# A change to a kernel

A Trainium2 kernel in raw Bass for eight cores. Each change is traced through the code before it is run; then its result is given, and at the end why.

## The inputs

From the reference program:

~~~python
D_MODEL = 2048
BATCH = 4
SEQ = 2048
DEPTH = 1
D_MIX = D_MODEL
ATTN_WIDTH = D_MIX // 2
GMLP_WIDTH = D_MIX - ATTN_WIDTH
ATTN_HEAD_DIM = 128
N_ATTN_HEADS = ATTN_WIDTH // ATTN_HEAD_DIM
DIFF_HALF = ATTN_HEAD_DIM // 2
ROPE_DIM = DIFF_HALF // 4
ROPE_THETA = 500000.0
N_GMLP_HEADS = 8
GMLP_HEAD_DIM = GMLP_WIDTH // N_GMLP_HEADS
CHUNK = 128
Q_BLOCK = 128
QK_WIDTH = N_ATTN_HEADS * 2 * DIFF_HALF
IN_WIDTH = 2 * QK_WIDTH + ATTN_WIDTH + 2 * GMLP_WIDTH
D_FF = 5632
CONV_WIDTH = 3
PLE_DIM = 256
EPS = 1e-6
kernel_name = "hybrid_diffattn_gmlp_convffn_encoder"
def setup_inputs(seed: int = 0) -> dict:
    key = jax.random.key(seed)
    ks = jax.random.split(key, 24)
    f32 = jnp.float32
    nrm = lambda k, shape, s: jax.random.normal(k, shape, f32) * s
    gain = lambda k, shape: 1.0 + 0.05 * jax.random.normal(k, shape, f32)
    L = DEPTH
    x = jax.random.normal(ks[0], (BATCH, SEQ, D_MODEL), f32)
    p = jax.random.normal(ks[1], (DEPTH, BATCH, SEQ, PLE_DIM), f32)
    positions = jnp.broadcast_to(jnp.arange(SEQ, dtype=jnp.int32), (BATCH, SEQ))
    return {
        "x": x,
        "p": p,
        "positions": positions,
        "g_mix": gain(ks[2], (L, D_MODEL)),
        "w_in": nrm(ks[3], (L, D_MODEL, IN_WIDTH), D_MODEL ** -0.5),
        "lambda_q1": nrm(ks[4], (L, DIFF_HALF), 0.1),
        "lambda_k1": nrm(ks[5], (L, DIFF_HALF), 0.1),
        "lambda_q2": nrm(ks[6], (L, DIFF_HALF), 0.1),
        "lambda_k2": nrm(ks[7], (L, DIFF_HALF), 0.1),
        "g_subln": gain(ks[8], (L, ATTN_HEAD_DIM)),
        "gmlp_ln_g": gain(ks[9], (L, GMLP_WIDTH)),
        "gmlp_ln_b": nrm(ks[10], (L, GMLP_WIDTH), 0.02),
        "w_spatial": nrm(ks[11], (L, N_GMLP_HEADS, CHUNK, CHUNK), CHUNK ** -0.5),
        "b_spatial": gain(ks[12], (L, N_GMLP_HEADS, CHUNK)),
        "w_out": nrm(ks[13], (L, D_MIX, D_MODEL), D_MIX ** -0.5),
        "g_ffn": gain(ks[14], (L, D_MODEL)),
        "w_up": nrm(ks[15], (L, D_MODEL, 2 * D_FF), D_MODEL ** -0.5),
        "conv_w": nrm(ks[16], (L, CONV_WIDTH, 2 * D_FF), CONV_WIDTH ** -0.5),
        "conv_b": nrm(ks[17], (L, 2 * D_FF), 0.02),
        "w_down": nrm(ks[18], (L, D_FF, D_MODEL), D_FF ** -0.5),
        "g_ple": gain(ks[19], (L, D_MODEL)),
        "w_ple_gate": nrm(ks[20], (L, D_MODEL, D_MODEL), D_MODEL ** -0.5),
        "w_ple_up": nrm(ks[21], (L, PLE_DIM, D_MODEL), PLE_DIM ** -0.5),
        "g_final": gain(ks[22], (D_MODEL,)),
    }
~~~

## The kernel

This version passes the check below. Parts that the changes do not touch are left out, as marked.

~~~python
import itertools
import math
import types
from contextlib import ExitStack
import numpy as np
import concourse.bass as bass
import concourse.mybir as mybir
from concourse.bass_utils import run_bass_kernel_spmd
F32 = mybir.dt.float32
BF16 = mybir.dt.bfloat16
I32 = mybir.dt.int32
AF = mybir.ActivationFunctionType
# ... lines 13 to 15 left out
S = 2048
NOWN = 1024
DFF = 5632
EPS = 1e-6
# ... lines 20 to 31 left out
class Reg:
    __slots__ = ("w", "r", "name")
    def __init__(self, name=""):
        self.w = None
        self.r = {}
        self.name = name
class DSem:
    def __init__(self, sem):
        self.sem = sem
        self.cnt = 0
class Eng:
    def __init__(self, name):
        self.name = name
        self.items = []
        self.sem = None
        self.cnt = 0
# ... lines 48 to 50 left out
class Plan:
    def __init__(self, sems):
        self.pool = list(sems)
# ... lines 54 to 57 left out
    def new_dsem(self):
        d = DSem(self.newsem())
        self.dsems.append(d)
        return d
    def _waits(self, e, reads, writes):
        deps = {}
        def add(tok):
            if tok is None:
                return
            sem, val = tok
            k = id(sem)
            if k in deps:
                if deps[k][1] < val:
                    deps[k] = (sem, val)
            else:
                deps[k] = (sem, val)
# ... lines 74 to 80 left out
        for k, (sem, val) in deps.items():
# ... lines 82 to 86 left out
            waits.append((sem, val))
# ... lines 88 to 97 left out
    def op(self, en, fn, reads=(), writes=(), inc=True):
        e = self.E[en]
        if e.sem is None or (e.cnt >= EPOCH and not e.pending):
            e.sem = self.newsem()
            e.owned.add(id(e.sem))
            e.cnt = 0
        waits = self._waits(e, reads, writes)
        tok = (e.sem, e.cnt + 1)
        e.items.append((waits, _freeze(fn), ("inc", e.sem) if inc else None))
        if inc:
            e.cnt += 1
            e.pending = False
        else:
            e.pending = True
        self._mark(tok, reads, writes)
    def dma(self, en, fn, dsem, reads=(), writes=(), after=()):
        e = self.E[en]
        waits = self._waits(e, reads, list(writes) + list(after))
        dsem.cnt += 16
        tok = (dsem.sem, dsem.cnt)
        e.items.append((waits, _freeze(fn), ("dma", dsem.sem)))
        self._mark(tok, reads, writes)
    def inherit(self, new, olds):
        for o in olds:
            for tok in ([o.w] if o.w else []) + list(o.r.values()):
                k = id(tok[0])
                if k not in new.r or new.r[k][1] < tok[1]:
                    new.r[k] = tok
    def barrier(self, engines=("pe", "act", "dve", "pool", "sp")):
        toks = []
        for n, e in self.E.items():
            assert not e.pending
            if e.sem is not None and e.cnt > 0:
                toks.append((e.sem, e.cnt))
        for d in self.dsems:
            if d.cnt > 0:
                toks.append((d.sem, d.cnt))
        for n in engines:
            e = self.E[n]
            waits = []
            for sem, val in toks:
                k = id(sem)
# ... lines 140 to 144 left out
                waits.append((sem, val))
            if waits:
                e.items.append((waits, None, None))
    def replay(self, en, eng):
        for waits, fn, post in self.E[en].items:
            for sem, val in waits:
                eng.wait_ge(sem, val)
# ... lines 152 to 157 left out
NB = 342
BLK = ((0, 342), (342, 342), (684, 342))
NT = 1026
def build_nc():
    nc = bass.Bass("TRN2", target_bir_lowering=False, dynamic_dma_scratch_size=4096)
    def din(name, shape, dt=F32):
        return nc.dram_tensor(name, list(shape), dt, kind="ExternalInput").ap()
    xo_d = din("xo", [2, 8, 128, 1024])
    xa_d = din("xa", [2, 8, 128, 1024])
    xh_d = din("xh", [2, 128, 1024])
# ... lines 168 to 182 left out
    wo_d = din("wo", [16, 128, 2048])
# ... lines 184 to 187 left out
    y_d = nc.dram_tensor("y", [16, 128, NOWN], F32, kind="ExternalOutput").ap()
    TOTAL = 225000 // 4
    with ExitStack() as es:
        big = es.enter_context(nc.sbuf_tensor("big", [128, TOTAL], F32))
        ps = es.enter_context(nc.psum_tensor("ps", [128, 8, 512], F32))
        sems = [es.enter_context(nc.semaphore("s%d" % i)) for i in range(100)]
        P = Plan(sems)
        off = [0]
        def carve(nbytes):
            o = off[0]
            off[0] += (nbytes + 31) // 32 * 32
            assert off[0] <= TOTAL * 4, off[0]
            return o
        def V(o, dt, *dims):
            n = 1
            for d_ in dims:
                n *= d_
            assert o % 4 == 0
            if dt == F32 or dt == I32:
                ap = big[:, o // 4:o // 4 + n]
                if dt == I32:
                    ap = ap.bitcast(I32)
            else:
                ap = big[:, o // 4:o // 4 + (n + 1) // 2].bitcast(BF16)
                if n % 2:
                    ap = ap[:, 0:n]
            if len(dims) == 2:
                ap = ap.rearrange("p (a b) -> p a b", a=dims[0])
            elif len(dims) == 3:
                ap = ap.rearrange("p (a b c) -> p a b c", a=dims[0], b=dims[1])
            return ap
        Z1 = carve(36864)
        Z2 = carve(32768)
        Z3 = carve(32768)
        Z5 = carve(32768)
        Z4 = carve(16640)
        Z6 = carve(16640)
        NW = 6
        ZW = carve(NW * 4096)
        ZT = carve(2 * 4128)
        ZR = carve(4128)
        ZRO = carve(4128)
# ... lines 230 to 235 stand in the diff
        lams = V(carve(32), F32, 8)
        neglam = lams[:, 4:5]
        wsTb = V(carve(2048), BF16, 8, 128)
        cw = V(carve(1408), F32, 88, 4)
        rtok = V(carve(96), F32, 24)
        stat = V(carve(512), F32, 128)
        ZQ = carve(1376)
        invf = V(carve(32), F32, 8)[:, 0:1]
        xga = V(Z1, BF16, 16, 1152)
        xgb = V(Z2, BF16, 16, 1024)
        kT = V(Z3, BF16, 8, 2048)
# ... lines 247 to 254 left out
        TC = V(ZT, F32, 1032)
        TS = V(ZT + 4128, F32, 1032)
        rown = V(ZR, F32, 1032)
        roth = V(ZRO, F32, 1024)
        KS = [V(ZS + i * 2080, BF16, 1040) for i in range(3)]
        KB = [V(ZS + i * 1040, BF16, 512) for i in range(6)]
        RT = [V(Z6 + 8256 + i * 2048, F32, 512) for i in range(4)]
        TO = [V(Z4 + i * 4096, F32, 1024) for i in range(2)]
        posi = V(Z4 + 8192, I32, NT)
        ang = V(Z4 + 12304, F32, NT)
        angk = V(Z6, F32, NT)
        angi = V(Z6 + 4128, I32, NT)
        gel = V(Z2, BF16, 9, 1024)
        biash = V(Z2 + 18432, F32, 8, 128)
        ut = [V(Z2 + 22528 + i * 4128, F32, 1032) for i in range(2)]
# ... lines 270 to 284 stand in the diff
        hg = V(Z5 - 64, BF16, 16, NT)
        ACT_O = [Z3 + i * 2048 for i in range(15)] + [Z4 + i * 2048 for i in range(16)]
        hf = [V(ZT + i * 4128, F32, 1032) for i in range(2)]
        ta = [V(ZR, F32, 1024), V(ZS, F32, 1024)]
        sgb = [V(ZS + 4096, BF16, 1024), V(ZE, BF16, 1024)]
        rffn = V(ZRO, F32, 1032)
        Rb = [Reg("bank%d" % i) for i in range(8)]
        R_c = Reg("const")
# ... lines 293 to 299 left out
        def pe(out, lhsT, rhs, start, stop, reads, writes, inc):
            P.op("pe", lambda e: e.matmul(out, lhsT=lhsT, rhs=rhs, start=start, stop=stop), reads=reads, writes=writes, inc=inc)
        def act(out, in_, func, reads, writes, **kw):
            P.op("act", lambda e: e.activation(out=out, in_=in_, func=func, **kw), reads=reads, writes=writes)
        def tt(out, a, b, op, reads, writes, en="dve"):
            P.op(en, lambda e: e.tensor_tensor(out=out, in0=a, in1=b, op=op), reads=reads, writes=writes)
        def stt(out, a, sc, b, op0, op1, reads, writes):
            P.op("dve", lambda e: e.scalar_tensor_tensor(out=out, in0=a, scalar=sc, in1=b, op0=op0, op1=op1), reads=reads, writes=writes)
        def tsc(out, a, s1, s2, op0, op1, reads, writes, en="dve"):
            if s2 is None:
                P.op(en, lambda e: e.tensor_scalar(out=out, in0=a, scalar1=s1, scalar2=None, op0=op0), reads=reads, writes=writes)
            else:
                P.op(en, lambda e: e.tensor_scalar(out=out, in0=a, scalar1=s1, scalar2=s2, op0=op0, op1=op1), reads=reads, writes=writes)
        def cpy(out, a, reads, writes, en="dve"):
            P.op(en, lambda e: e.tensor_copy(out=out, in_=a), reads=reads, writes=writes)
        WU = []
        def four(w, a, b):
            return [w[a, u] for u in range(4)] if b is None else [w[t] for t in range(a, b)]
# ... lines 318 to 325 stand in the diff
            gr.append((a0_, n_))
            a0_ += n_
        ffn_order = []
        for gi, (p0, npr) in enumerate(gr):
            ffn_order += [("up", gi, p) for p in range(p0 + (1 if gi else 0), p0 + npr)]
            if gi + 1 < len(gr):
                ffn_order.append(("up", gi + 1, gr[gi + 1][0]))
            ffn_order.append(("down", gi, 0))
        for kind, gi, p in ffn_order:
            if kind == "up":
                WU += [wup_d[p], wup_d[44 + p]]
            else:
# ... lines 338 to 343 stand in the diff
                self.once = once
                self.reg = Reg("w")
                self.ds = P.new_dsem()
        wfree = [Slot(ZW + i * 4096) for i in range(NW)]
        wlive = []
        wnext = [0]
        wuse = [0]
        def pump(limit=1000, reads=()):
            while wfree and wnext[0] < min(limit, len(WU)):
                sl = wfree.pop(0)
                src = WU[wnext[0]]
                wnext[0] += 1
                dst = V(sl.o, BF16, 2048) if len(src.shape) == 2 else V(sl.o, BF16, src.shape[1], 128)
                P.dma("pool", lambda e: e.dma_start(out=dst, in_=src), sl.ds, reads=reads, writes=[sl.reg])
                wlive.append(sl)
        def take(n=1):
            got = wlive[wuse[0]:wuse[0] + n]
            assert len(got) == n
            wuse[0] += n
# ... lines 363 to 373 stand in the diff
            P.dma(en, lambda e: e.dma_start(out=dst, in_=src), P.new_dsem(), writes=[cr[nm]], after=after)
        cload("gcols", gcols, gcols_d)
        DS_x = [P.new_dsem() for _ in range(4)]
        x_i = [0]
        sq_i = [0]
        R_XS = [Reg() for _ in range(4)]
        R_SQ = [Reg() for _ in range(2)]
        R_ACC = [Reg(), Reg()]
        R_xgb = [[Reg() for _ in range(16)] for _ in range(2)]
        R_xga = [[Reg() for _ in range(16)] for _ in range(3)]
        x_q = []
        def x_issue(src):
# ... lines 386 to 388 left out
            P.dma("sp", lambda e: e.dma_start(out=XS[s], in_=src), DS_x[s], writes=[R_XS[s]])
            x_q.append(s)
        def load_piece(c0, dst, R_dst, a, i):
# ... lines 392 to 395 left out
            tsc(dst[:, k1, c0:c0 + 512], xs[:, 1, :], gcols[:, 0, k1:k1 + 1], None, ALU.mult, None, [R_XS[s], cr["gcols"]],
# ... lines 397 to 399 left out
            else:
# ... lines 401 to 403 left out
                tt(ACC[a], ACC[a], SQ[q], ALU.add, [R_SQ[q]], [R_ACC[a]])
            if i == 7:
                tt(ACC[a][:, 0:512], ACC[a][:, 0:512], ACC[a][:, 512:1024], ALU.add, [], [R_ACC[a]])
        def load_halo(a, i):
# ... lines 408 to 415 left out
            P.op("dve", lambda e: e.tensor_reduce(out=dst, in_=SQ[q].rearrange("p (k n) -> p n k", k=8), axis=AX.X, op=ALU.add),
                 reads=[R_SQ[q]], writes=[R_ACC[a]])
            if i == 1:
                tt(ACC[a][:, 0:128], ACC[a][:, 0:128], ACC[a][:, 128:256], ALU.add, [], [R_ACC[a]])
                for k in range(1, 16):
                    R_xga[2][k] = R_xga[2][0]
        def lnexp(dst, R_dst):
            act(dst, dst, AF.Ln, [], [R_dst])
            act(dst, dst, AF.Exp, [], [R_dst], scale=-0.5)
        def rstd_bcast(acc, R_acc, n, dst, R_dst, b, scale=1.0 / D):
            pe(ps[:, b, 0:n], onesf, acc, True, True, [R_acc, R_c], [Rb[b]], True)
            tsc(dst, ps[:, b, 0:n], scale, EPS, ALU.mult, ALU.add, [Rb[b]], [R_dst])
            lnexp(dst, R_dst)
        def rstd_tok(acc, R_acc, ntile, t0, R_dst, b):
            for t in range(ntile):
                pe(ps[:, b, t:t + 1], acc[:, t * 128:(t + 1) * 128], onesf[:, 0:1], True, True, [R_acc, R_c], [Rb[b]], t == ntile - 1)
            dst = rtok[:, t0:t0 + ntile]
            tsc(dst, ps[:, b, 0:ntile], 1.0 / D, EPS, ALU.mult, ALU.add, [Rb[b]], [R_dst])
# ... lines 434 to 436 left out
        def lambdas():
            for i in range(2):
                tt(lamt[:, i, :], lamv[:, 2 * i, :], lamv[:, 2 * i + 1, :], ALU.mult, [cr["lamv"]], [R_lam])
                P.op("dve", lambda e: e.tensor_reduce(out=lams[:, i:i + 1], in_=lamt[:, i, :], axis=AX.X, op=ALU.add), writes=[R_lam])
            act(lams[:, 2:4], lams[:, 0:2], AF.Exp, [], [R_lam])
            tt(lams[:, 4:5], lams[:, 3:4], lams[:, 2:3], ALU.subtract, [], [R_lam])
            tsc(lams[:, 4:5], lams[:, 4:5], -0.2, None, ALU.add, None, [], [R_lam])
            tsc(gsubc, gsubc, 0.8, None, ALU.mult, None, [cr["gsub"]], [R_lam])
        def table_steps(which, n, tabs, rstd, R_r, R_t):
# ... lines 446 to 448 left out
            P.inherit(cr["pos"], R_XS + [R_ang])
            P.dma("sp", lambda e: e.dma_start(out=pi, in_=pos_d[which]), P.new_dsem(), writes=[cr["pos"]])
            yield
            cpy(a, pi, [cr["pos"]], [R_ang])
            tsc(a, a, invf, None, ALU.mult, None, [cr["invf"]], [R_ang])
# ... lines 454 to 476 left out
        R_KS = [Reg() for _ in range(3)]
        DS_k = [P.new_dsem() for _ in range(3)]
# ... lines 479 to 482 left out
        def move(st, R_st, ds, pieces, n, dstT, R_list, col, after):
            rg = Reg()
            for d0, hh, s0, m in pieces:
                P.dma("sp", lambda e: e.dma_start(out=dstT[d0:d0 + m, hh, col:col + n], in_=st[s0:s0 + m, 0:n]), ds,
                      reads=[R_st], after=after)
                R_list[hh].append(rg)
            rg.w = (ds.sem, ds.cnt)
# ... lines 490 to 529 left out
        R_tca = [Reg()]
        R_kT = [[[] for _ in range(8)] for _ in range(2)]
# ... lines 532 to 534 left out
        DS_kb = [P.new_dsem() for _ in range(6)]
# ... lines 536 to 548 left out
        def k_mm(t, blk, b):
# ... lines 550 to 552 left out
            wt = V(kslots[t].o, BF16, 16, 128)
# ... lines 554 to 651 left out
        for _ in steps:
# ... lines 653 to 665 left out
        P.dma("sp", lambda e: e.dma_start(out=biash, in_=bsb_d), P.new_dsem(), writes=[R_bias])
        for r in R_KS:
            P.inherit(r, R_KB)
        TB = [(0, 1, 2), (3, 4, 5)]
# ... lines 670 to 693 left out
        TB = [(0, 1, 2), (3, 4, 5)]
        def b3(ap, m=NB):
            return ap[:, 0:3 * m].rearrange("p (a b) -> p a b", a=3)
        def gu_tile(t):
            (sl,) = take()
            wt = V(sl.o, BF16, 16, 128)
            bs = TB[t % 2]
# ... lines 701 to 708 left out
        def spatial_bias():
            for i in range(2):
                pe(ps[:, 4 + i, :], onesb, wsTb[:, 4 * i:4 * i + 4, :].rearrange("p a b -> p (a b)"), True, True, [R_c, cr["wsT"]],
                   [Rb[4 + i]], True)
                for k in range(4):
                    hh = 4 * i + k
                    stt(biash[:, hh, :], ps[:, 4 + i, k * 128:(k + 1) * 128], lncols[:, 1, hh:hh + 1], biash[:, hh, :], ALU.mult, ALU.add,
# ... lines 716 to 722 left out
        tsc(mr, bnmv[:, :, 1], EPS, None, ALU.add, None, [], [R_bn])
        lnexp(mr, R_bn)
        R_RQ = [R_ut[0], R_ut[1], Reg(), Reg()]
        vn_work = list(range(9))
        def vn_hook():
            for t in vn_work[:2]:
                P.op("dve", lambda e: e.tensor_scalar(out=gel[:, t, :], in0=gel[:, t, :], scalar1=bnmv[:, t, 0:1], scalar2=mr[:, t:t + 1],
                                                      op0=ALU.subtract, op1=ALU.mult), reads=[R_bn], writes=[R_gel[t]])
            del vn_work[:2]
        RQ = [ut[0], ut[1], V(ZRO + 640, F32, 342), V(ZRO + 640 + 1376, F32, 342)]
        for r in (R_RQ[2], R_RQ[3]):
            P.inherit(r, R_roth)
        R_qb = [[Reg() for _ in range(3)] for _ in range(8)]
        sp_i = [0]
        def spatial_mm():
# ... lines 738 to 745 left out
            stt(sx.rearrange("p (a b) -> p a b", a=4), ps[:, b, :].rearrange("p (a b) -> p a b", a=4), lncols[:, 0, hh:hh + 1],
                biash[:, hh, :].unsqueeze(1).broadcast_to([128, 4, 128]), ALU.mult, ALU.add, [Rb[b], R_bias, cr["lncols"]], [R_sx])
# ... lines 748 to 752 left out
        def q_mm(t):
            (sl0[t],) = take()
            wt = V(sl0[t].o, BF16, 16, 128)
            bs = TB[t % 2]
            for bi, (x0, m) in enumerate(BLK):
                for kc in range(16):
                    pe(ps[:, bs[bi], 0:m], wt[:, kc, :], xga[:, kc, x0:x0 + m], kc == 0, kc == 15, [sl0[t].reg] + xra(x0, m, kc),
                       [Rb[bs[bi]]], kc == 15)
# ... lines 761 to 764 left out
        pa, ra = ps[:, 0:3, 0:NB], [Rb[0], Rb[1], Rb[2]]
        pb, rb = ps[:, 3:6, 0:NB], [Rb[3], Rb[4], Rb[5]]
        tt(b3(ut[0]), pa, b3(TC), ALU.mult, ra + R_tca, [R_ut[0]])
        tt(b3(ut[1]), pa, b3(TS), ALU.mult, ra + R_tca, [R_ut[1]])
        for bi, (x0, m) in enumerate(BLK):
            for which, (tab, base, s, op) in enumerate(((TS, 0, s1, ALU.subtract), (TC, 1, s2, ALU.add))):
                tmp, R_tmp = RQ[2 + which], R_RQ[2 + which]
                tt(tmp, ps[:, 3 + bi, 0:NB], tab[:, x0:x0 + m], ALU.mult, [Rb[3 + bi]] + R_tca, [R_tmp])
                if which == 0:
                    tt(KS[s][:, x0:x0 + m], ut[0][:, x0:x0 + m], tmp, ALU.subtract, [R_ut[0], R_tmp], [R_KS[s]])
                else:
                    tt(KS[s][:, x0:x0 + m], tmp, ut[1][:, x0:x0 + m], ALU.add, [R_ut[1], R_tmp], [R_KS[s]])
        move(KS[s1], R_KS[s1], DS_k[s1], rope_pieces(0), NT, qT, R_qm, 0, oldx)
        move(KS[s2], R_KS[s2], DS_k[s2], rope_pieces(1), NT, qT, R_qm, 0, oldx)
        for t in range(2, 8):
            q_mm(t)
            s = kslot()
            bs = TB[t % 2]
            tt(b3(KS[s]), ps[:, bs[0]:bs[0] + 3, 0:NB], b3(rown), ALU.mult, [Rb[i] for i in bs] + R_rown, [R_KS[s]])
            move(KS[s], R_KS[s], DS_k[s], rest_pieces(t - 2), NT, qT, R_qm, 0, oldx)
# ... lines 785 to 787 left out
        def spatial_halo():
            for hh in range(8):
                pe(ps[:, 7, 2 * hh:2 * hh + 2], gel[:, 8, hh * 128:(hh + 1) * 128], wsTb[:, hh, 0:2], True, True, [R_gel[8], cr["wsT"]], [Rb[7]],
                   hh == 7)
            hx = ut[0][:, 0:16].rearrange("p (a b) -> p a b", a=8)
            tt(hx, ps[:, 7, 0:16].rearrange("p (a b) -> p a b", a=8), lncols[:, 0, :].unsqueeze(2).broadcast_to([128, 8, 2]), ALU.mult,
               [Rb[7], cr["lncols"]], [R_ut[0]])
            tt(hx, hx, biash[:, :, 0:2], ALU.add, [R_bias], [R_ut[0]])
            tt(mixG[:, :, 1024:1026], mixG[:, :, 1024:1026], hx, ALU.mult, [R_ut[0]], R_u)
# ... lines 797 to 803 stand in the diff
            P.dma("sp", lambda e: e.dma_start(out=h[:, 2 * i:2 * i + 2, 512:684], in_=src_h[1][i][:, :, 0:172]), DS_h[i], after=oldh)
            for j in (2 * i, 2 * i + 1):
                for b in range(2):
                    R_h[j][b].w = (DS_h[i].sem, DS_h[i].cnt)
        def h_last(i, gate, after=()):
            P.dma("sp", lambda e: e.dma_start(out=h[:, 2 * i:2 * i + 2, 684:1024], in_=src_h[1][i][:, :, 172:512]), DS_h[i],
# ... lines 810 to 838 stand in the diff
        units = [(b, hh) for b in range(3) for hh in range(8)]
        LAG = 2
        for i in range(2):
            P.op("dve", lambda e: e.memset(qz[i], 0.0), writes=[R_qz[i]])
        def q_pad(u):
            b, hh = units[u]
            for c in range(2):
                cpy(qz[u % 2][64 * c:64 * c + 64, c, :], qT[64 * c:64 * c + 64, hh, b * NB:(b + 1) * NB], R_qm[hh] + [R_qb[hh][b]],
                    [R_qz[u % 2]])
        q_pad(0)
        def emit_qk(k):
            u, kt = k // 16, k % 16
            b, hh = units[u]
            s = k % 2
# ... lines 853 to 859 stand in the diff
            (b, hh), kt = units[k // 16], k % 16
            p = k % NP
# ... lines 862 to 895 stand in the diff
            tt(OO, XO[:, 0, :], LA[:, 0, :], ALU.mult, [R_XO, R_la], [R_oo])
# ... lines 897 to 906 stand in the diff
            else:
                act(RM, RM, AF.Exp, [], [R_rm], scale=-0.5)
        def post_out(u):
            b, hh = units[u]
            stt(mixA[:, hh, b * NB:(b + 1) * NB], OO, gsubc, RM, ALU.mult, ALU.mult, [R_oo, R_rm, R_lam], [R_qb[hh][b]])
        later_sq = []
        def flush_sq(n=100):
            while later_sq and n > 0:
                later_sq.pop(0)()
                n -= 1
        def add_sq(b, j, hd):
            ha = hacc[:, b * NB:(b + 1) * NB]
            if j == 0:
                act(ha, hd, AF.Square, [R_h[j][b]], [R_hacc[b]])
            else:
                act(hsq, hd, AF.Square, [R_h[j][b]], [R_hsq])
                tt(ha, ha, hsq, ALU.add, [R_hsq], [R_hacc[b]])
        def wout_gen(b, ob, late=None):
            for j in range(16):
                (sl,) = take()
                wt = V(sl.o, BF16, 16, 128)
                bk = ob[j % len(ob)]
                for n_, kc in enumerate(list(range(8, 16)) + list(range(8))):
                    src = mixA if kc < 8 else mixG
                    rr = [R_qb[kc][b]] if kc < 8 else [R_u[kc - 8]]
                    pe(ps[:, bk, 0:NB], wt[:, kc, :], src[:, kc % 8, b * NB:(b + 1) * NB], n_ == 0, n_ == 15, [sl.reg] + rr, [Rb[bk]],
                       n_ == 15)
                    if n_ == 15:
                        release([sl])
                        hd = h[:, j, b * NB:(b + 1) * NB]
                        tt(hd, hd, ps[:, bk, 0:NB], ALU.add, [Rb[bk]], [R_h[j][b]])
                        if late is not None:
                            late(j, hd)
                        else:
                            later_sq.append(lambda b=b, j=j, hd=hd: add_sq(b, j, hd))
                    yield 1
        def fill(gen, n):
            for _ in range(n):
                if next(gen, None) is None:
                    break
# ... lines 947 to 967 stand in the diff
                elif not sp_done[0]:
                    spatial_halo()
                    sp_done[0] = True
# ... lines 971 to 988 stand in the diff
                if 1 <= u <= 4:
                    h_first(u - 1, gate)
# ... lines 991 to 1013 stand in the diff
        for r in R_hg:
            P.inherit(r, oldk)
        hacc2 = LA[:, 1, :]
        hq = [RM, LA[:, 0, :]]
        R_r0, R_r1 = Reg(), Reg()
        R_hq = [R_rm, R_r0]
# ... lines 1020 to 1038 stand in the diff
                rr = [R_qb[kc][2]] if kc < 8 else [R_u[kc - 8]]
                pe(ps[:, bk, 0:NB], wt[:, kc, :], src[:, kc % 8, 2 * NB:NT], n_ == 0, n_ == 15, [sl.reg] + rr, [Rb[bk]], n_ in (14, 15))
            if n1 == 16:
                release([sl])
# ... lines 1043 to 1081 stand in the diff
                pe(ps[:, bk, 0:NB], onesf, acc, True, True, [Ra, R_c], [Rb[bk]], True)
                tsc(rffn[:, b * NB:(b + 1) * NB], ps[:, bk, 0:NB], 1.0 / D, EPS, ALU.mult, ALU.add, [Rb[bk]], [R_rf])
            lnexp(rffn[:, 0:NT], R_rf)
        R_hf = [Reg(), Reg()]
        R_ta = [Reg(), Reg()]
        R_sg = [Reg(), Reg()]
        R_act = [Reg() for _ in range(31)]
        actb = [V(o, BF16, 1024) for o in ACT_O]
        for r in R_hf:
            P.inherit(r, R_P)
        P.inherit(R_ta[0], [R_rm, R_r0, R_r1])
        P.inherit(R_ta[1], [R_XO, R_oo] + R_P)
        P.inherit(R_sg[0], [R_XO, R_oo] + R_P)
        for i in range(31):
            P.inherit(R_act[i], oldk + wonce if i < 15 else [r for l in R_qb for r in l] + [r for l in R_qm for r in l] + R_u)
# ... lines 1097 to 1099 left out
            P.op("pool", lambda e: e.memset(hf[i][:, 0:1], 0.0), writes=[R_hf[i]])
        first_tile = [True]
        def up_pair(p):
            slot = p % 31
            for sel in range(2):
                (sl,) = take()
                wt = V(sl.o, BF16, 16, 128)
                blk = sel * 44 + p
                s = f_i[0] % 2
# ... lines 1109 to 1117 stand in the diff
                    ffn_rstd()
                    P.inherit(R_sg[1], R_hacc)
                tt(hf[s][:, 1:1 + NT].rearrange("p (a b) -> p a b", a=3), ps[:, bs[0]:bs[0] + 3, 0:NB], b3(rffn), ALU.mult,
                   [Rb[i] for i in bs] + [R_rf], [R_hf[s]])
                act(ta[s], hf[s][:, 1:1025], AF.Identity, [R_hf[s], cr["cw"]], [R_ta[s]], scale=cw[:, blk, 1:2], bias=cw[:, blk, 3:4])
                stt(ta[s], hf[s][:, 0:1024], cw[:, blk, 0:1], ta[s], ALU.mult, ALU.add, [R_hf[s], cr["cw"]], [R_ta[s]])
                stt(ta[s], hf[s][:, 2:1026], cw[:, blk, 2:3], ta[s], ALU.mult, ALU.add, [R_hf[s], cr["cw"]], [R_ta[s]])
                if sel == 0:
                    act(sgb[p % 2], ta[s], AF.Silu, [R_ta[s]], [R_sg[p % 2]])
                else:
                    tt(actb[slot], ta[s], sgb[p % 2], ALU.mult, [R_ta[s], R_sg[p % 2]], [R_act[slot]])
        PB = [(6, 7), (0, 1), (2, 3), (4, 5)]
        R_xp = [Reg() for _ in range(16)]
        xp = V(Z5, BF16, 16, 1024)
        sqb = hf
        sq2 = [V(ZT, F32, 1024), V(ZT + 4128, F32, 1024)]
# ... lines 1134 to 1136 left out
        def sumsq(j):
            hd = h[:, j, 0:1024]
            if j == 0:
                act(hac3, hd, AF.Square, [R_h[j][0]], [R_ta[0]])
            else:
                act(sq2[j % 2], hd, AF.Square, [R_h[j][0]], [R_hf[j % 2]])
                tt(hac3, hac3, sq2[j % 2], ALU.add, [R_hf[j % 2]], [R_ta[0]])
        def down(gi, last):
            p0, npr = gr[gi]
            if last:
                for r in R_xp:
                    P.inherit(r, R_hg)
            for j in range(16):
                (sl,) = take()
                wt = V(sl.o, BF16, npr, 128)
                bs = PB[dn_i[0] % 4]
                dn_i[0] += 1
                for i in range(npr):
                    slot = (p0 + i) % 31
                    for bk in range(2):
                        pe(ps[:, bs[bk], :], wt[:, i, :], actb[slot][:, bk * 512:(bk + 1) * 512], i == 0, i == npr - 1,
                           [sl.reg, R_act[slot]], [Rb[bs[bk]]], i == npr - 1)
                release([sl])
                tt(h2(j), h2(j), ps[:, bs[0]:bs[0] + 2, :], ALU.add, [Rb[bs[0]], Rb[bs[1]]], [R_h[j][0], R_h[j][1], R_h[j][2]])
                if last:
                    act(xp[:, j, :], h[:, j, 0:1024], AF.Copy, [R_h[j][0], cr["gcols"]], [R_xp[j]], scale=gcols[:, 2, j:j + 1])
# ... lines 1163 to 1167 left out
        for kind, gi, p in ffn_order:
            if kind == "up":
                up_pair(p)
                if done_dn[0] == 2:
                    ups_after[0] += 1
                    if ups_after[0] == 4:
                        cload("pT", pTb, pT_d, "pool", after=R_act[15:31])
                        cload("wpu", wpu, wpu_d, "pool", after=R_act[15:31])
# ... lines 1176 to 1179 left out
        R_gt = [Reg() for _ in range(4)]
        for r in R_gt:
            P.inherit(r, R_act[15:31])
        for i in range(8):
            sl = Slot(Z3 + i * 4096)
            P.inherit(sl.reg, R_act[0:15] + R_hg)
            wfree.append(sl)
        for i in range(2):
            sl = Slot(Z4 + 20480 + i * 4096)
            P.inherit(sl.reg, R_act[15:31])
            wfree.append(sl)
        pump()
        wgs = take(16)
        def blk_rstd(bk, b):
            c0 = bk * 512
            pe(ps[:, b, :], onesf, hac3[:, c0:c0 + 512], True, True, [R_hc[bk], R_c], [Rb[b]], True)
            tsc(rffn[:, c0:c0 + 512], ps[:, b, :], 1.0 / D, EPS, ALU.mult, ALU.add, [Rb[b]], [R_rb[bk]])
# ... lines 1197 to 1199 left out
        R_hb = [[Reg() for _ in range(16)] for _ in range(2)]
        R_s2 = [Reg() for _ in range(2)]
        for bk in range(2):
# ... lines 1203 to 1216 left out
        DS_y = [P.new_dsem() for _ in range(4)]
# ... lines 1218 to 1248 left out
        for bk in range(2):
            c0 = bk * 512
            for j in range(16):
                wt = V(wgs[j].o, BF16, 16, 128)
# ... lines 1253 to 1280 left out
        for n_, e_ in P.E.items():
            assert not e_.pending, n_
        with nc.Block() as block:
            @block.tensor
            def _(eng):
                P.replay("pe", eng)
            @block.scalar
            def _(eng):
                P.replay("act", eng)
            @block.vector
            def _(eng):
                P.replay("dve", eng)
            @block.gpsimd
            def _(eng):
                P.replay("pool", eng)
            @block.sync
            def _(eng):
                P.replay("sp", eng)
    return nc
def make_in_maps(inp):
# ... lines 1301 to 1328 left out
    bs = sq("b_spatial")
# ... lines 1330 to 1368 left out
~~~

## The check

Each version is built for the chip and then run in the instruction-level simulator with its race detector on. The run must end, and the outputs must be finite and agree with the reference within bounds. A version can fail by a data race, a semaphore race, a deadlock, NaN or inf, wrong values, a read of memory that it has not written, or a refusal by the build. The simulator fills memory that was never written with NaN and refuses most reads of bytes that still belong to an earlier tile.

## Change 1, to the kernel above

~~~diff
--- before.py
+++ after.py
@@ -230,6 +230,7 @@
         ZS = carve(3 * 2080)
         onesf = V(carve(512), F32, 128)
         onesb = V(carve(256), BF16, 128)
+        selw = [V(carve(256), BF16, 128) for _ in range(2)]
         gcols = V(carve(256), F32, 4, 16)
         lncols = V(carve(64), F32, 2, 8)
         gsubc = V(carve(32), F32, 8)[:, 0:1]
@@ -270,15 +271,16 @@
         to = Z5 + 16384
         lamv = V(to + 160, F32, 4, 64)
         lamt = V(to + 1184, F32, 2, 64)
-        Pb = [V(o, BF16, 2, NB) for o in [ZT + i * 1368 for i in range(6)] + [ZS + 4104]]
+        ZH = [Z1 + 4104 * j + 2736 for j in range(8)]
+        Pb = [V(o, BF16, 2, NB) for o in [ZT + i * 1368 for i in range(6)] + [ZS + 4104] + ZH[0:5]]
         NP = len(Pb)
         XO = V(ZS, F32, 2, NB)
         OO = V(ZS + 2736, F32, NB)
         qz = [V(o, BF16, 2, NB) for o in (ZRO + 2052, carve(1376))]
         R0, R1, RM = [V(ZR + i * 1368, F32, NB) for i in range(3)]
         LA = V(ZR, F32, 2, NB)
-        S3 = [V(ZRO + i * 684, BF16, NB) for i in range(3)]
-        RS = RM
+        S3 = [[V(ZRO + i * 684, BF16, NB) for i in range(3)], [V(o, BF16, NB) for o in (ZH[5], ZH[5] + 684, ZH[6])]]
+        RS = V(ZH[7], F32, NB)
         hsq = V(ZQ, F32, NB)
         h = V(Z1, F32, 16, NT)
         ZE = Z1 + 65664
@@ -318,8 +320,9 @@
         WU += four(wk_d, 2, 8) + four(wv_d, 0, None) + four(wk_d, 0, 2) + four(wv_d, 1, None)
         WU += four(wu_d, 0, 4) + four(wgv_d, 0, None) + four(wu_d, 4, 8) + four(wgv_d, 1, None)
         WU += [wq_d[t] for t in range(8)]
-        for _ in range(3):
+        for _ in range(2):
             WU += [wo_d[t] for t in range(16)]
+        WU += [wo_d[t] for t in list(range(8, 16)) + list(range(8))]
         gr = []
         a0_ = 0
         for n_ in GROUPS:
@@ -338,6 +341,7 @@
                 p0, npr = gr[gi]
                 WU += [wdn_d[j, :, p0:p0 + npr, :] for j in range(16)]
         WU += [wg_d[t] for t in range(16)]
+        W_LAST = 8 + 8 + 16 + 8 + 32
         class Slot:
             def __init__(self, o, once=False):
                 self.o = o
@@ -363,11 +367,15 @@
             return got
         def release(sls):
             for sl in sls:
-                if not sl.once:
+                if not (sl.once and wuse[0] > W_LAST):
                     wfree.append(sl)
             pump()
         P.op("dve", lambda e: e.memset(onesf, 1.0), writes=[R_c])
         P.op("dve", lambda e: e.memset(onesb, 1.0), writes=[R_c])
+        P.op("dve", lambda e: e.memset(selw[0], 0.0), writes=[R_c])
+        P.op("dve", lambda e: e.memset(selw[1], 0.0), writes=[R_c])
+        for g in range(4):
+            P.op("dve", lambda e: e.memset(selw[g % 2][32 * g:32 * g + 32, :], 1.0 / 32), writes=[R_c])
         cr = {}
         def cload(nm, dst, src, en="sp", after=()):
             cr[nm] = Reg(nm)
@@ -797,7 +805,7 @@
         R_h = [[Reg() for _ in range(3)] for _ in range(16)]
         oldh = R_xga[0] + R_xga[1] + R_xga[2] + oldb + R_gel + R_ut + [R_bias]
         DS_h = [P.new_dsem() for _ in range(8)]
-        DS_hh = P.new_dsem()
+        DS_hh = [P.new_dsem() for _ in range(2)]
         src_h = [[xa_d[bk, i].rearrange("p (a b) -> p a b", a=2) for i in range(8)] for bk in range(2)]
         def h_first(i, gate):
             P.dma("sp", lambda e: e.dma_start(out=h[:, 2 * i:2 * i + 2, 0:512], in_=src_h[0][i]), DS_h[i], after=gate + oldh)
@@ -810,29 +818,23 @@
                   reads=[R_h[2 * i][0]], after=gate + list(after) + oldh)
             for j in (2 * i, 2 * i + 1):
                 R_h[j][2].w = (DS_h[i].sem, DS_h[i].cnt)
-        def h_tail(after):
-            for i in range(2):
-                src = xh_d[i].rearrange("p (a b) -> p a b", a=8)[:, :, 0:2]
-                P.dma("sp", lambda e: e.dma_start(out=h[:, 8 * i:8 * i + 8, 1024:1026], in_=src), DS_hh, after=list(after) + oldh)
-            for j in range(16):
-                R_h[j][2].r = {0: (DS_hh.sem, DS_hh.cnt)}
-        SM = h[:, 0, 684:1026]
-        LB = [h[:, 1, 684:1026], h[:, 2, 684:1026]]
-        R_sm, R_la, R_lb, R_yb = Reg(), Reg(), Reg(), Reg()
-        DS_l, DS_yb = P.new_dsem(), P.new_dsem()
-        for r in (R_sm, R_lb):
-            P.inherit(r, oldh)
+        def h_tail(i, after=()):
+            src = xh_d[i].rearrange("p (a b) -> p a b", a=8)[:, :, 0:2]
+            P.dma("sp", lambda e: e.dma_start(out=h[:, 8 * i:8 * i + 8, 1024:1026], in_=src), DS_hh[i], after=list(after) + oldh)
+            for j in range(8 * i, 8 * i + 8):
+                R_h[j][2].r = {0: (DS_hh[i].sem, DS_hh[i].cnt)}
         R_P = [Reg() for _ in range(NP)]
         for r in R_P:
-            P.inherit(r, R_tca + R_KS)
+            P.inherit(r, R_tca + R_KS + oldh)
         R_XO, R_oo, R_qz = Reg(), Reg(), [Reg(), Reg()]
         for r in [R_XO, R_oo]:
             P.inherit(r, R_KS)
-        R_s3, R_rm, R_hsq = [Reg() for _ in range(3)]
-        R_rs = R_rm
+        R_s3, R_rs, R_la, R_rm, R_hsq = [Reg(), Reg()], Reg(), Reg(), Reg(), Reg()
+        P.inherit(R_rs, oldh)
+        P.inherit(R_s3[1], oldh)
         for r in (R_la, R_rm):
             P.inherit(r, R_rown)
-        for r in [R_s3] + R_qz:
+        for r in [R_s3[0]] + R_qz:
             P.inherit(r, [R_bn] + R_roth + R_RQ[2:])
         hacc = V(ZE, F32, 684)
         R_hacc = [Reg(), Reg()]
@@ -853,7 +855,7 @@
             rq = R_kT[0][hh] if kt < 8 else R_kT[1][hh]
             for c in range(2):
                 pe(ps[:, 2 * s + c, 0:NB], kT[:, hh, kt * 128:(kt + 1) * 128], qz[u % 2][:, c, :], True, True,
-                   (rq if kt in (0, 8) else []) + [R_qz[u % 2]], [Rb[2 * s + c]], c == 1)
+                   rq + [R_qz[u % 2]], [Rb[2 * s + c]], c == 1)
             p = k % NP
             act(Pb[p], ps[:, 2 * s:2 * s + 2, 0:NB], AF.Exp, [Rb[2 * s], Rb[2 * s + 1]], [R_P[p]], scale=0.125)
         def emit_av(k):
@@ -862,34 +864,27 @@
             for c in range(2):
                 pe(ps[:, 4 + c, 0:NB], Vt[:, kt, hh * 128:(hh + 1) * 128], Pb[p][:, c, :], kt == 0, kt == 15,
                    [R_P[p], R_V[kt][hh // 4]], [Rb[4 + c]], c == 1)
-            if kt % 4 == 3:
-                for w in range(8):
+            if kt % 8 == 7:
+                for w in range(16):
                     g = w % 4
-                    pp = (k - 3 + w // 2) % NP
-                    pe(ps[32 * g:32 * g + 32, 6, 0:NB], onesb[:, 0:32], Pb[pp][:, w % 2, :], kt == 3 and w < 4, kt == 15 and w >= 4,
-                       [R_P[pp], R_c], [Rb[6]], w == 7)
+                    pp = (k - 7 + w // 2) % NP
+                    pe(ps[32 * g:32 * g + 32, 6, 0:NB], onesb[:, 0:32], Pb[pp][:, w % 2, :], kt == 7 and w < 4, kt == 15 and w >= 12,
+                       [R_P[pp], R_c], [Rb[6]], w == 15)
             if kt == 15:
                 cpy(XO, ps[:, 4:6, 0:NB], [Rb[4], Rb[5]], [R_XO])
-                cpy(SM, ps[:, 6, 0:NB], [Rb[6]], [R_sm])
-                yb = y_d[0, 4 * (k // 16 % 2):4 * (k // 16 % 2) + 4, 0:NB]
-                P.dma("sp", lambda e: e.dma_start(out=yb, in_=h[0:128:32, 0, 684:1026]), DS_yb, reads=[R_sm], writes=[R_yb])
-                P.dma("sp", lambda e: e.dma_start(out=LA, in_=yb[0:2, :].partition_broadcast(128)), DS_l, reads=[R_yb], writes=[R_la])
-                P.dma("sp", lambda e: e.dma_start(out=h[:, 1:3, 684:1026], in_=yb[2:4, :].partition_broadcast(128)), DS_l, reads=[R_yb],
-                      writes=[R_lb])
-                R_la.w = R_lb.w = (DS_l.sem, DS_l.cnt)
-        def split3(src, rr):
-            cpy(S3[0], src, rr, [R_s3])
-            tt(RS, src, S3[0], ALU.subtract, rr + [R_s3], [R_rs])
-            cpy(S3[1], RS, [R_rs], [R_s3])
-            tt(S3[2], RS, S3[1], ALU.subtract, [R_rs], [R_s3])
-        def sum3(w):
-            for i in range(3):
-                pe(ps[:, 7, 0:NB], w, S3[i], i == 0, i == 2, [R_s3, R_c], [Rb[7]], i == 2)
-        def post_add(u):
-            for c in range(2):
-                tt(LA[:, c, :], LA[:, c, :], LB[c], ALU.add, [R_lb], [R_la])
-        def post_ln(u):
-            act(LA, LA, AF.Ln, [], [R_la])
+                split3(ps[:, 6, 0:NB], [Rb[6]], 0)
+        def split3(src, rr, i):
+            S, Rs = S3[i], R_s3[i]
+            cpy(S[0], src, rr, [Rs])
+            tt(RS, src, S[0], ALU.subtract, rr + [Rs], [R_rs])
+            cpy(S[1], RS, [R_rs], [Rs])
+            tt(S[2], RS, S[1], ALU.subtract, [R_rs], [Rs])
+        def sum3(w, i):
+            for n in range(3):
+                pe(ps[:, 6, 0:NB], w, S3[i][n], n == 0, n == 2, [R_s3[i], R_c], [Rb[6]], n == 2)
+        def post_ln(u, c):
+            sum3(selw[c], 0)
+            act(LA[:, c, :], ps[:, 6, 0:NB], AF.Ln, [Rb[6]], [R_la])
         def post_exp(u):
             act(LA, LA, AF.Exp, [], [R_la], scale=-1.0)
         def post_o(u):
@@ -897,10 +892,10 @@
             stt(LA[:, 1, :], XO[:, 1, :], neglam, LA[:, 1, :], ALU.mult, ALU.mult, [R_XO, R_lam], [R_la])
             tt(OO, OO, LA[:, 1, :], ALU.add, [R_la], [R_oo])
             tt(RM, OO, OO, ALU.mult, [R_oo], [R_rm])
-            split3(RM, [R_rm])
+            split3(RM, [R_rm], 1)
         def post_b(u):
-            sum3(onesb)
-            tsc(RM, ps[:, 7, 0:NB], 1.0 / 128, EPS, ALU.mult, ALU.add, [Rb[7]], [R_rm])
+            sum3(onesb, 1)
+            tsc(RM, ps[:, 6, 0:NB], 1.0 / 128, EPS, ALU.mult, ALU.add, [Rb[6]], [R_rm])
         def post_rs(u, i):
             if i == 0:
                 act(RM, RM, AF.Ln, [], [R_rm])
@@ -947,21 +942,22 @@
         sp_done = [False]
         wonce = []
         gen = itertools.chain(wout_gen(0, [7]), wout_gen(1, [7]))
-        FILL = [0, 0, 3, 2, 2, 2, 2, 2, 3, 2, 2, 2, 2, 3, 3, 2]
+        FILL = [1, 1, 1, 1, 2, 1, 1, 1, 1, 1, 1, 2, 1, 1, 0, 0]
         nstep = 16 * 24
         for k in range(nstep + LAG):
             u, st = k // 16, k % 16
-            if u == 23 and st == 0:
-                for i in range(7):
-                    sl = Slot(Z3 + i * 4096, True)
-                    P.inherit(sl.reg, R_kT[0][i] + R_kT[1][i])
-                    wfree.append(sl)
-                    wonce.append(sl.reg)
+            if 17 <= u < 24 and st == 0:
+                i = u - 17
+                sl = Slot(Z3 + i * 4096, True)
+                P.inherit(sl.reg, R_kT[0][i] + R_kT[1][i])
+                wfree.append(sl)
+                wonce.append(sl.reg)
                 pump()
             if k < nstep:
                 emit_qk(k)
-            nf = FILL[st] if 9 <= u < 24 else 0
-            fill(gen, nf - nf // 2)
+            fl = 9 * 16 + 8 <= k < nstep
+            if fl:
+                fill(gen, FILL[2 * st % 16])
             if u < 9 and st in (3, 8, 12):
                 if sp_i[0] < 16:
                     spatial_mm()
@@ -971,18 +967,17 @@
                     for r in R_hacc:
                         P.inherit(r, R_ut)
             ka = k - LAG
-            if u >= 2 and st == 1:
-                post_b(u - 2)
             if ka >= 0 and ka % 16 != 0:
                 if ka % 16 == 1:
                     emit_av(ka - 1)
                 emit_av(ka)
-            fill(gen, nf // 2)
+            if fl:
+                fill(gen, FILL[2 * st % 16 + 1])
             if u >= 24:
                 continue
             if u < 23 and st == 9:
                 q_pad(u + 1)
-            if st in (12, 14):
+            if st in (2, 12):
                 flush_sq(1)
             gate = [R_P[k % NP]]
             if st == 6:
@@ -991,23 +986,27 @@
                 elif 7 <= u <= 8:
                     h_first(2 * u - 10, gate)
                     h_first(2 * u - 9, gate)
-                elif 10 <= u < 16:
-                    h_last(u - 8, gate)
+                elif 10 <= u < 14:
+                    h_last(u - 6, gate)
+                    if u == 13:
+                        h_tail(1)
             if u >= 1:
-                if st == 8:
-                    post_add(u - 1)
+                if st == 5:
+                    post_ln(u - 1, 0)
+                if st == 7:
+                    post_ln(u - 1, 1)
                 if st == 10:
-                    post_ln(u - 1)
-                if st == 11:
                     post_exp(u - 1)
                 if st == 11:
                     post_o(u - 1)
             if u >= 2:
                 if st == 3:
+                    post_b(u - 2)
+                if st == 6:
                     post_rs(u - 2, 0)
-                if st == 4:
+                if st == 8:
                     post_rs(u - 2, 1)
-                if st == 5:
+                if st == 9:
                     post_out(u - 2)
         oldk = [r for l in (R_kT[0] + R_kT[1]) for r in l] + [r for l in R_V for r in l]
         R_hg = [Reg() for _ in range(16)]
@@ -1020,19 +1019,20 @@
         def hg_copy(j):
             act(hg[:, j, 0:2 * NB], h[:, j, 0:2 * NB], AF.Copy, [R_h[j][0], R_h[j][1], cr["gcols"]], [R_hg[j]], scale=gcols[:, 1, j:j + 1])
         def late(j, hd):
-            if j == 0:
+            if j == OJ[0]:
                 act(hacc2, hd, AF.Square, [R_h[j][2]], [R_r1])
             else:
                 act(hq[j % 2], hd, AF.Square, [R_h[j][2]], [R_hq[j % 2]])
                 tt(hacc2, hacc2, hq[j % 2], ALU.add, [R_hq[j % 2]], [R_r1])
             act(hg[:, j, 2 * NB:NT], hd, AF.Copy, [R_h[j][2], cr["gcols"]], [R_hg[j]], scale=gcols[:, 1, j:j + 1])
         lsl = {}
-        def wl(j, n0, n1):
+        def wl(m, n0, n1):
+            j = OJ[m]
             if n0 == 0:
-                (lsl[j],) = take()
-            sl = lsl[j]
+                (lsl[m],) = take()
+            sl = lsl[m]
             wt = V(sl.o, BF16, 16, 128)
-            bk = j % 6
+            bk = m % 6
             for n_ in range(n0, n1):
                 kc = (n_ + 8) % 16
                 src = mixA if kc < 8 else mixG
@@ -1043,39 +1043,46 @@
                 hd = h[:, j, 2 * NB:NT]
                 tt(hd, hd, ps[:, bk, 0:NB], ALU.add, [Rb[bk]], [R_h[j][2]])
                 late(j, hd)
+        OJ = list(range(8, 16)) + list(range(8))
+        fill(gen, 16)
+        post_b(22)
         post_rs(22, 0)
         post_rs(22, 1)
         post_out(22)
+        fill(gen, 8)
+        post_ln(23, 0)
+        fill(gen, 12)
+        post_ln(23, 1)
         fill(gen, 1000)
-        post_add(23)
         for i in range(2):
-            h_last(i, [], [R_sm, R_lb])
-        h_tail([R_sm, R_lb])
-        post_ln(23)
+            h_last(i, [], R_P)
         post_exp(23)
         post_o(23)
         flush_sq()
-        for j in range(8):
+        for j in OJ[:6]:
             hg_copy(j)
-        for j in range(4):
-            wl(j, 0, 15)
+        for n in range(4):
+            wl(n, 0, 15)
         post_b(23)
+        for i in range(2, 4):
+            h_last(i, [], R_P + [R_rs, R_s3[1]])
+        h_tail(0, R_P + [R_rs, R_s3[1]])
         post_rs(23, 0)
         post_rs(23, 1)
         post_out(23)
         for r in (R_r0, R_r1):
             P.inherit(r, [R_la])
-        for j in range(8, 16):
+        for j in OJ[6:]:
             hg_copy(j)
-        for j in range(4, 6):
-            wl(j, 0, 15)
-        for j in range(6):
-            wl(j, 15, 16)
-        for j in range(6, 16):
-            wl(j, 0, 16)
+        for n in range(4, 6):
+            wl(n, 0, 15)
+        for n in range(6):
+            wl(n, 15, 16)
+        for n in range(6, 16):
+            wl(n, 0, 16)
         R_rf = Reg("rffn")
         def ffn_rstd():
-            P.inherit(R_rf, [R_s3] + R_qz)
+            P.inherit(R_rf, [R_s3[0]] + R_qz)
             for b in range(3):
                 acc, Ra = (hacc[:, b * NB:(b + 1) * NB], R_hacc[b]) if b < 2 else (hacc2, R_r1)
                 bk = 6 + b % 2
@@ -1109,9 +1116,9 @@
                 f_i[0] += 1
                 bs = TB[s]
                 for bi, (x0, m) in enumerate(BLK):
-                    for kc in range(16):
-                        pe(ps[:, bs[bi], 0:m], wt[:, kc, :], hg[:, kc, x0:x0 + m], kc == 0, kc == 15, [sl.reg, R_hg[kc]], [Rb[bs[bi]]],
-                           kc == 15)
+                    for n_, kc in enumerate(OJ):
+                        pe(ps[:, bs[bi], 0:m], wt[:, kc, :], hg[:, kc, x0:x0 + m], n_ == 0, n_ == 15, [sl.reg, R_hg[kc]], [Rb[bs[bi]]],
+                           n_ == 15)
                 release([sl])
                 if first_tile[0]:
                     first_tile[0] = False
~~~

### Trace

1. Hunks in order.
 - Carves `selw`, two bf16 [128,128] tiles.
 - `ZH[j]` names the tail of h row j. `Pb` grows from 7 to 12 using `ZH[0:5]`, `S3` becomes two sets (second in `ZH[5]`, `ZH[6]`), and `RS` moves to `ZH[7]`.
 - The third wo pass is reordered to 8..15, 0..7.
 - `W_LAST` and `release` let "once" slots recycle.
 - Memsets for `selw`.
 - `DS_hh` becomes two; `h_tail(i)` is split; SM, LB, `DS_l`, `DS_yb` go; inherits change.
 - `emit_qk` always lists `rq`.
 - Bank 6 sums come every 8 tiles, and the DRAM round trip becomes `split3`/`sum3`. `post_b` moves from bank 7 to 6.
 - New FILL, early kT slots, new post schedule, new tail with `OJ`, `R_rf` inherit, and `up_pair` in OJ order.

2. Space. Z1, Z2, Z3, Z5, Z4, Z6: 168448. ZW 24576 gives 193024; ZT 201280; ZR 205408; ZRO 209536; ZS 215776. onesf, onesb: 216544; selw: 217056; gcols, lncols, gsubc: 217408. lams, wsTb, cw, rtok, stat, ZQ, invf: 222912; the qz carve: 224288. The limit is 225000, so 712 bytes stay free. Lines 247 to 254 are left out; no further carve is printed.

3. ZH geometry. An h row is 1026*4 = 4104 bytes and column 684 starts at 2736, so each tail has 1368 bytes. A `Pb` is 2*342*2 = 1368; three S3 planes take 684 each, two in row 5 and one in row 6; RS takes 1368 in row 7. All offsets divide by 4. The last tail ends at 32832, inside Z1 (36864), which xga filled. `h_first` writes columns 0:684 only, so it is disjoint. First writers: R_P, R_rs and R_s3[1] inherit `oldh`, which holds all of R_xga, and the xga readers in `q_mm` are emitted earlier. Closed.

4. selw. For g = 0..3 the memset writes 1/32 at partitions 32g..32g+31 of `selw[g % 2]`, after zeros, on one engine under R_c. Starts 0, 32, 64, 96 match quadrants. In `emit_av`, w uses component w%2 and quadrant w%4, so quadrants 0 and 2 hold c=0 and 1 and 3 hold c=1. Each quadrant has 32 equal rows, so 32*(1/32) restores each sum, and 1/32 is exact in bf16. `sum3(selw[c], 0)` gives the denominator of c on all partitions. The three-term split keeps nearly fp32 precision.

5. Does bank 6 hold an open group when `sum3` starts one? LAG is 2, so kt=7 is emitted at st=9 and kt=15 at st=1 of the next unit. The group is open from st 9 to st 1. `post_b` is at st 3, `post_ln` at 5 and 7: all outside. The kt=7 matmuls with w<4 carry start, one per quadrant; w 4..15 and the kt=15 ones add. The Trainium skill's PSUM page says `first_mm` clears the bank only on the quadrants written, so the four starts do not disturb each other. Readers (split3, Ln, tsc) list Rb[6], so the next PE write waits, and PE with DVE or ACT on that bank cannot collide. The printed spatial halo and wout use bank 7. The bank in `spatial_mm` is left out; bank 6 was already an open group there in the passing kernel from st 5 on.

6. Pb lifetime. At `emit_av(k)` with kt=7, pp runs k-7..k, while `emit_qk(k+2)` has already written slot (k+2)%12. The live span k-7..k+2 is ten slots of 12. At kt=15 it is the same. Closed.

7. Post pipeline for unit u. st 1: XO and S3[0] take u-1. st 3: `post_b(u-2)` reads S3[1] from `post_o(u-2)` at st 11 of the previous unit. st 6, 8: RM for u-2. st 9: `post_out(u-2)` uses OO. st 11: `post_o(u-1)` overwrites OO, RM and S3[1]. st 5 and 7 fill LA, last read one unit earlier. RS serves both splits under R_rs. LA (ZR..+2736) and RM (from +2736) are disjoint. DVE takes one PSUM input in `tt(RS, src, S[0])`, which is legal.

8. Fill. FILL sums to 16 over 8 steps, so one j per 8 steps. It begins at k=152 (u=9, st=8). kc=7 is the sixteenth matmul, at st 14; `post_out(7)` comes at u=9, st 9. Pass two begins at k=280 (u=17, st 8), and `post_out(15)` is at u=17, st 9. At k=384, 13 j are done and 48 matmuls are left, taken by 16+8+12+rest. The inc=False matmuls left pending are followed by incremented PE operations that depend on no waiter for them. No cycle.

9. Early slots. At u=17+i, kT head i has its last use in unit 16+i, all emitted. Would the inherit miss the reads at kt other than 0 and 8? `rq + [R_qz[u % 2]]` now records each one, and its last token carries an increment. Slot i is exactly head i's 4096 bytes. Closed.

10. Recycling. WU has 16+16+8 = 40 entries before wo, so W_LAST = 72 is the end of pass two. With wuse=72 the 13 slots hold indices 72..84. Later a once slot is not returned, so none ever holds FFN weights (88 on). `P.inherit(R_act[i], oldk + wonce ...)` runs after all `wl` reads and catches them. `release` of the 72nd precedes the 73rd take.

11. h loads. `h_last` runs i=4..7 at u=10..13, after `h_first` at u=7,8; `h_tail(1)` follows the last and sets .r for rows 8..15. At the end i=0,1 (rows 0..3) wait R_P, with all AV reads emitted. i=2,3 come after `post_b(23)` and wait R_P, R_rs, R_s3[1], covering row 4 (P), rows 5 and 6 (S3[1]) and row 7 (RS). `h_tail(0)` waits the same. The `wl` add writes R_h[j][2], so it waits both DS_h and its DS_hh. DS_hh[i] has one DMA each, so no increments mix. The third DMA on DS_h[i] reads R_h[2i][0], hence follows the first two. Net semaphores fall by one.

12. Tail. S3[0] of unit 23 is written at k=385. `post_b(22)` reads S3[1] before `post_o(23)` rewrites it, and `post_out(22)` precedes `post_o(23)`. wl(0..3, 0..15) uses kc up to 6 (unit 22, finished); kc=7 waits on `post_out(23)`. Slot takes follow OJ, as WU does. `late` initialises hacc2 at j=8, the first called, after R_r1 inherits R_la. `hg_copy` covers all 16 rows over both loops. `up_pair` starts at n_=0 and stops at n_=15. R_rf covers S3[0] and qz, which lie in ZRO; S3[1] does not.

13. Forecast: no fault was met. The riskiest new access is the late h load over the borrowed tails in rows 0..7, closed by `h_last(i, [], R_P + [R_rs, R_s3[1]])`; next is bank 6 reuse, closed by the st 3, 5, 7 schedule between groups. The remaining doubt is the 712-byte margin beside the lines left out. The version should pass.

Verdict before the run: it passes the check (chance of passing: 87 in 100).

### Result

The version passed the check. It also gave the right result on a Trainium2 chip.

## Why change 1 passed

A near version failed with a data race:

~~~text
RaceCondition: Single-core race (core 0)
WRITE(big) without proper synchronization with prior op WRITE(big) that updates s49 to 16, but this WRITE only waited on s49 >= 0. The prior op is SDMA packets on SWDGE queue 0 (qPoolDynamic) engines 0,1,2,3,4,5,6,7,8,9,10,11,12,13,14,15 (#84 on engine 0).
Prior Instruction I-18301 :  PL DMACopy out=[dt.bfloat16@big_set+49152:[[112500, 128], [1, 2048]]] in=[dt.float32@wo_set+786432:[[2048, 128], [1, 2048]]] queue=qPoolDynamic mode=Copy oob_is_err=True cce_op=AluOpType.bypass single_packet=False ant_dge_precooked=False  update:S[s49]+=16
[cut]
~~~

From that version to this one:

~~~diff
--- before.py
+++ after.py
@@ -947,5 +947,5 @@
         for k in range(nstep + LAG):
             u, st = k // 16, k % 16
-            if u >= 17 and st == 0:
+            if 17 <= u < 24 and st == 0:
                 i = u - 17
                 sl = Slot(Z3 + i * 4096, True)
@@ -956,5 +956,5 @@
             if k < nstep:
                 emit_qk(k)
-            fl = 9 <= u < 24
+            fl = 9 * 16 + 8 <= k < nstep
             if fl:
                 fill(gen, FILL[2 * st % 16])
@@ -1045,5 +1045,5 @@
                 late(j, hd)
         OJ = list(range(8, 16)) + list(range(8))
-        fill(gen, 10)
+        fill(gen, 16)
         post_b(22)
         post_rs(22, 0)
@@ -1052,5 +1052,5 @@
         fill(gen, 8)
         post_ln(23, 0)
-        fill(gen, 8)
+        fill(gen, 12)
         post_ln(23, 1)
         fill(gen, 1000)
~~~

The early slots could most easily have broken at their upper edge. `17 <= u < 24` gives i = 0..6, so the slots end at Z3+28672. `hg = V(Z5 - 64, ...)` starts at Z5-64 = Z3+32704, clear of them. The hg registers inherit only `oldk`, never `wonce`, so they order no hg write behind a slot's DMA whose weights no matmul has read yet.

The near version had `u >= 17`. The loop runs to k = 385, so k = 384 (u = 24, st = 0) made an eighth slot, i = 7, at Z3+28672 to Z3+32768. The message names a DMA into `big_set+49152` in bf16, byte 98304, which is 69632+28672: exactly that slot. Its source offset 786432 is 3 × 262144, so `wo_d[3]`, a third-pass weight. Row 0 of hg begins at byte 102336, inside the slot's last 64 bytes. The second write is not named; likely it is `hg_copy(0)`. `R_act` does inherit `wonce`, which points away from the activation writes.

The deciding rule comes from the code and the message: an aliased write must be ordered behind the earlier DMA's completion, and here it "only waited on s49 >= 0". The Trainium skill's DMA page agrees that only the full count of 16 means the data has landed.

The trace in hindsight. The forecast was right, but its reasons miss the nearest danger. Steps 9 and 10 bound the slots by kT heads and `wonce`; neither asks about u = 24 nor compares the slots with hg at Z5-64. Steps 5, 6, 8 and 11 recount correctly: bank 6 is closed at st 3, 5 and 7, ten of twelve slots are live, FILL sums to 16, and tail loads wait on their borrowers.
Step 12 is false in "S3[0] and qz, which lie in ZRO": only `qz[0]` lies there, at ZRO+2052; `qz[1]` is in its own `carve(1376)`.
Steps 2 and 5 leaned on left-out lines (further carves, the `spatial_mm` bank). The build and the run settle both doubts.

To carry over. When a change recycles a dead buffer as DMA slots inside a loop with lag iterations, evaluate the slot index on those extra trips, and compare each slot's byte range with every later view, including one that starts before its zone, checking that the view's register inherits the slot's.
